# A change to a kernel

A Trainium2 kernel in raw Bass. Each change is traced through the code before it is run; then its result is given, and at the end why.

## The inputs

From the reference program:

~~~python
D_MODEL = 1024
BATCH = 1
SEQ = 256
DEPTH = 2
GRID_W = 64
CTX_LEN = 256
Q_BLOCK = 128
ROPE_BASE = 10000.0
EPS = 1e-6
MLA_HEADS = 8
MLA_NOPE = 64
MLA_ROPE = 32
MLA_QK = MLA_NOPE + MLA_ROPE
MLA_V = 64
MLA_Q_RANK = 384
MLA_KV_RANK = 256
GQA_HEADS = 8
GQA_KV_HEADS = 2
GQA_GROUP = GQA_HEADS // GQA_KV_HEADS
GQA_DIM = 64
FOUR_GROUPS = 4
FOUR_GROUP_DIM = 128
FOUR_WIDTH = FOUR_GROUPS * FOUR_GROUP_DIM
D_FF = 2816
CONV_W = 3
N_BRANCH = 3
KV_COLS = MLA_KV_RANK + MLA_ROPE + 2 * GQA_KV_HEADS * GQA_DIM
Q_COLS = MLA_Q_RANK + GQA_HEADS * GQA_DIM
FOUR_START = KV_COLS + Q_COLS
GATE_START = FOUR_START + FOUR_WIDTH
IN_COLS = GATE_START + N_BRANCH * D_MODEL
A_HEADS = 8
A_HEAD_DIM = 64
A_WIDTH = A_HEADS * A_HEAD_DIM
DILATED_PATTERNS = ((128, 1), (512, 4), (2048, 16))
A_HALF_STEPS = 64
A_BLOCK = 64
REL_BUCKETS = 32
REL_MAX_DISTANCE = 1024
B_HEADS = 4
B_KEY_DIM = 128
B_VAL_DIM = 256
B_K_WIDTH = B_HEADS * B_KEY_DIM
B_V_WIDTH = B_HEADS * B_VAL_DIM
CHUNK = 32
def setup_inputs(seed=0):
    out = dict(first_inputs(seed))
    for name, value in second_inputs(seed + 1).items():
        if name != "x":
            out[name + "_2"] = value
    return out
def setup_inputs(seed=0):
    import zlib
    import numpy as np
    out = dict(_drawn_inputs(seed))
    spreads = {}
    factors = {'ctx': 2.968,
     'b_mod': 3.808,
     'g_norm1': 8.0,
     'g_norm2': 6.056,
     'g_cq': 8.0,
     'g_ckv': 8.0,
     'g_qn_mla': 8.0,
     'g_kn_mla': 8.0,
     'g_qn_gqa': 8.0,
     'g_kn_gqa': 8.0,
     'conv_b': 8.0,
     'gla_gate_up_2': 2.674,
     'gla_gate_bias_2': 7.741,
     'gla_norm_2': 28.764,
     'hgrn_lower_bounds_2': 8.0,
     'hgrn_norm_2': 25.542,
     'rel_bias_2': 8.0}
    for name, (base, spread) in spreads.items():
        noise = np.random.default_rng([zlib.crc32(name.encode()), seed]).standard_normal(out[name].shape)
        drawn = base * np.exp(spread * noise) if base else spread * noise
        out[name] = __import__('jax').numpy.asarray(drawn.astype(out[name].dtype))
    for name, factor in factors.items():
        out[name] = (out[name] * factor).astype(out[name].dtype)
    return out
~~~

## The kernel

This version passes the check below. Parts that the changes do not touch are left out, as marked.

~~~python
from contextlib import ExitStack
import concourse.bass as bass
import numpy as np
from concourse import mybir
F32 = mybir.dt.float32
F32R = mybir.dt.float32r
U32 = mybir.dt.uint32
ALU = mybir.AluOpType
ACT = mybir.ActivationFunctionType
AX = mybir.AxisListType
P = 128
D = 1024
KD = D // P
SEQ = 256
DEPTH = 2
# ... lines 16 to 28 left out
MOD_TILES = MOD // P
# ... lines 30 to 53 left out
COLS = 256
CHUNK8 = KD * COLS
DOWN_ROWS = (6, 6, 5, 5)
AFTER_DOWN = tuple(COLS * k for k in DOWN_ROWS[1:] + (KD,))
OUT_ROWS = 6
GEMM_BANKS = 4
SHEET_ROWS = [109, 88, 109, 88, 52, DEPTH * MOD_TILES, 2 * KD]
T_TAP0, T_TAP1, T_G1, T_G2, T_CKV, T_CQ = 0, 44, 88, 96, 104, 106
T_TAP2, T_CONVB = 0, 44
T_GATE_BIAS, T_GLA, T_HGRN, T_LB = 0, 8, 16, 28
# ... lines 64 to 69 stand in the diff
class Units:
    def __init__(self):
        self.turn, self.made, self.reads = 0, 0, [0] * GEMM_BANKS
        self.loop = None
    def bank(self):
        b = self.turn % GEMM_BANKS
# ... lines 76 to 78 left out
    def event(self):
        self.made += 1
        return self.made_now()
    def made_now(self):
        return self.made if self.loop is None else self.loop[0] * self.loop[1] + self.made
    def reads_now(self, b, back=0):
        n = self.reads[b] - back
        return n if self.loop is None or not self.loop[2][b] else self.loop[0] * self.loop[2][b] + n
    def enter(self, i, banks, events):
        per = [0] * GEMM_BANKS
        for j in range(banks):
            per[(self.turn + j) % GEMM_BANKS] += 1
# ... lines 91 to 97 left out
class Tally:
    def __init__(self, sem):
        self.sem, self.n, self.loop = sem, 0, None
# ... lines 101 to 136 left out
def two_block_kernel(nc, a, out):
    ctx = ExitStack()
    with ctx:
        def sb(name, shape, dt=F32):
            return ctx.enter_context(nc.sbuf_tensor(name, shape, dt))
        def sem(name):
            return ctx.enter_context(nc.semaphore(name))
        pb = [ctx.enter_context(nc.psum_tensor(f"bank{i}", [P, 512], F32)) for i in range(8)]
# ... lines 145 to 151 left out
        sil_c = sb("sil_c", [P, KD, 2])
        mod_t = sb("mod_t", [P, DEPTH, MOD_TILES, 2])
# ... lines 154 to 158 left out
        RAW, SPLIT, ACTS, X = (sum(SIZES[:i]) for i in range(4))
# ... lines 160 to 168 left out
        def rows(n, at, words):
            start, region = [r for r in regions if r[0] <= at][-1]
            return region[0:n, at - start:at - start + words]
        def view(at, *shape):
            return shaped(rows(P, at, int(np.prod(shape))), shape)
# ... lines 174 to 178 left out
            return (rounded(name + "_coarse", at, *shape), rounded(name + "_fine", at + int(np.prod(shape)), *shape))
        raw_w = view(RAW, RING, SLOT)
        w_co, w_fi = parts("weights", SPLIT, PAIRS, SLOT)
        hT = parts("normed", ACTS, KD, 512)
        squares = view(X, 4 * D)
# ... lines 184 to 191 stand in the diff
        diff_sb = rows(HEADS, X + 21136, DIFFS)
        kT = view(SPLIT, 10, 512)
        latq = view(SPLIT + 5120, 3, 512)
        w_uq_sb = view(SPLIT + 6656, 3, 768)
        o_both = rounded("branch_out", X, 4, 2, KD * P).rearrange("p t s (k n) -> p t s k n", k=KD)
# ... lines 197 to 209 left out
        gate_rows = rows(2 * KD, X + 17024, 512)
# ... lines 211 to 238 left out
        lrT = rows(2 * GATE_RANK, X + 24064, SEQ)
        up_sb = shaped(rows(2 * GATE_RANK, X + 16384, 2 * 512), (2, 512))
# ... lines 241 to 250 left out
        gate_dram = nc.dram_tensor("gate_rows", [2 * DEPTH, 2 * KD, P], F32, kind="Internal").ap()
        diff_dram = nc.dram_tensor("bias_by_distance", [HEADS, DIFFS], F32, kind="Internal").ap()
        first_loaded = sem("first_loaded")
        x_loaded, loaded = sem("x_loaded"), sem("loaded")
        landed = [sem(f"weights_landed{i}") for i in range(RING)]
        coarse_ready, fine_ready = sem("coarse_ready"), sem("fine_ready")
# ... lines 257 to 262 stand in the diff
        x_done = sem("x_done")
        roots_ready, xn_ready = sem("roots_ready"), sem("xn_ready")
        h_coarse, h_ready, act_coarse = sem("h_coarse"), sem("h_ready"), sem("act_coarse")
        ukv_loaded, uq_loaded, dft_loaded = sem("ukv_loaded"), sem("uq_loaded"), sem("dft_loaded")
        raw_ready, sq_ready, ssh_ready = sem("raw_ready"), sem("sq_ready"), sem("ssh_ready")
        rsh_ready, nrm_ready = sem("rsh_ready"), sem("nrm_ready")
        scores_done, max_done, exp_done = sem("scores_done"), sem("max_done"), sem("exp_done")
        pT_done, pT_copied, biased = sem("pT_done"), sem("pT_copied"), sem("biased")
        conv_mid, silu_done, m_done = sem("conv_mid"), sem("silu_done"), sem("m_done")
        bias_loaded, up_cleared, up_loaded = sem("bias_loaded"), sem("up_cleared"), sem("up_loaded")
        tri_loaded, ln_loaded, ln_root = sem("tri_loaded"), sem("ln_loaded"), sem("ln_root")
        abs_ready, lng_ready, gate_ready = sem("abs_ready"), sem("lng_ready"), sem("gate_ready")
        d_ready, exps_ready = sem("d_ready"), sem("exps_ready")
        qe_ready, kd_ready, qd_ready = sem("qe_ready"), sem("kd_ready"), sem("qd_ready")
        scan_read, o_sq, y_ready = sem("scan_read"), sem("o_sq"), sem("y_ready")
        f_ready, lb_ready, lb_diff = sem("f_ready"), sem("lb_ready"), sem("lb_diff")
        out_saved = sem("out_saved")
# ... lines 280 to 287 left out
        def _(pe):
# ... lines 289 to 306 left out
            def begin():
                b = u.bank()
                if u.loop is not None or u.reads[b] > 1:
                    pe.wait_ge(bank_read[b], u.reads_now(b, 1))
                return pb[b]
            def end(mm):
                mm.then_inc(gemm_done, 1)
                u.event()
            def evacuated(reads=None):
                for b in range(GEMM_BANKS):
                    if u.reads[b]:
                        pe.wait_ge(bank_read[b], u.reads_now(b) if reads is None else reads[b])
# ... lines 319 to 332 left out
            def transposes(ins, parts_in=P, width=P):
                ps = begin()
                for j, blk in enumerate(ins):
                    w = blk.shape[1]
                    mm = nc.tensor.transpose(ps[0:w, j * width:j * width + parts_in], blk, ident[0:parts_in, 0:parts_in])
                end(mm)
# ... lines 339 to 358 left out
                ps = begin()
                for k in range(k_rows):
                    mm = nc.tensor.matmul(ps[:, 0:n], acts[:, k, t * P:(t + 1) * P], w[:, k, c0:c0 + n],
                                          start=(k == 0), stop=(k == k_rows - 1))
                end(mm)
            def mod_product():
# ... lines 365 to 378 stand in the diff
                    mod_copied.append((b, u.reads[b]))
            def norm(nt, project=False):
                for t in range(nt):
                    seen_next(xn_ready)
                    for half in range(2):
# ... lines 384 to 458 left out
            def heads_loop(heads, score, value, p_sb, pT_sb, keys_of, scores_read, fill, fills, after):
                base = seen[scores_read].n
                seen[scores_read].next(heads)
                for i in range(heads + 3):
                    if i < heads:
# ... lines 464 to 467 left out
                        nc.tensor.matmul(pb[4 + J % 2][:, 0:keys_of(i)[1] * P], q, k, start=True, stop=True).then_inc(scores_done, 1)
                    if 2 <= i < heads + 2:
# ... lines 470 to 473 left out
                        for kt in range(keys_of(i - 2)[1]):
                            mm = nc.tensor.transpose(pb[6 + J % 2][:, kt * P:(kt + 1) * P],
# ... lines 476 to 489 left out
            def gate_transposes():
                evacuated()
                ps = begin()
                for l in range(DEPTH):
                    for use, sec in enumerate((2, 5)):
                        blk = mod_t[:, l, sec * KD:(sec + 1) * KD, :].rearrange("p k s -> p (k s)")
# ... lines 496 to 498 left out
            def fourier(l):
# ... lines 500 to 502 left out
                for j in range(times + 1):
                    if j < times:
                        s, g = divmod(j, FOUR_GROUPS)
                        ps = begin()
                        b = (u.turn - 1) % GEMM_BANKS
# ... lines 508 to 512 left out
                    if j >= 1:
                        b, n = copied[j - 1]
                        pe.wait_ge(bank_read[b], n)
# ... lines 516 to 574 left out
            def ffn_down(l):
                nt = items_of(l)
                made = seen[m_done].n
                with pe.Fori(0, D // COLS) as i:
                    enter_loop(i, nt, 3 + nt, [1] * 4, True)
                    k0, accs = 0, []
                    for part, rows in enumerate(DOWN_ROWS):
                        w = split_weights(rows, COLS)
                        pe.wait_ge(m_done, made + k0 + rows)
                        for t in range(nt):
                            if part == 0:
                                accs.append(begin())
                            mm = token_rows(accs[t][:, 0:COLS], mT_parts, k0, t, w, rows, COLS, part == 0, part == 3)
                            if part == 3:
                                end(mm)
                        if part < 3:
                            end(mm)
                        k0 += rows
# ... lines 593 to 598 stand in the diff
                mod_product()
            pe.wait_ge(loaded, 16 * OTHER_LOADS)
# ... lines 601 to 607 stand in the diff
                norm(4, project=True)
                project(l)
                latents(l)
                heads_prep(l)
                attend(l)
                if l == 0:
# ... lines 614 to 727 left out
            for grp in range(2):
                v = vb[:, :, grp * 512:(grp + 1) * 512]
                for d in range(2):
# ... lines 731 to 734 left out
                    scan_out(d, B_VAL, v, pb[6:8], chained)
# ... lines 736 to 758 left out
        def _(act):
# ... lines 760 to 771 left out
            def take():
                b = u.bank()
                act.wait_ge(gemm_done, u.event())
                return b, pb[b]
            def skip(n=1):
                for _ in range(n):
                    u.bank()
                    u.event()
            def read(ins, b):
                ins.then_inc(bank_read[b], 1)
# ... lines 782 to 786 left out
            def evacuated():
                for b in range(GEMM_BANKS):
                    if u.reads[b]:
                        act.wait_ge(bank_read[b], u.reads_now(b))
            def seen_next(s, by=1):
                act.wait_ge(s, seen[s].next(by))
            def copy_out(dst, m=P, n=512):
                b, ps = take()
                read(nc.scalar.copy(dst, ps[0:m, 0:n]), b)
# ... lines 796 to 821 left out
            def norm(l, second, nt, updates):
# ... lines 823 to 826 left out
                nc.scalar.activation(small[:, 4:4 + nt], small[:, 0:nt], ACT.Sqrt, scale=1.0 / D,
                                     bias=eps[:, 0:1]).then_inc(roots_ready, 1)
# ... lines 829 to 832 left out
                for t in range(nt):
# ... lines 834 to 836 left out
                    for k in range(4):
                        m = nc.scalar.activation(affine[:, t % 2, k, :], ps[:, k * P:(k + 1) * P], ACT.Identity,
                                                 scale=mod_gain[:, l, second, k, t // 2:t // 2 + 1],
                                                 bias=mod_t[:, l, 3 * KD * second + k, t // 2:t // 2 + 1])
# ... lines 841 to 843 left out
                    act.wait_ge(bank_read[b], u.reads_now(b))
# ... lines 845 to 867 left out
            def latents(l):
# ... lines 869 to 879 left out
                nc.scalar.activation(small[:, 24:28], small[:, 16:20], ACT.Sqrt, scale=1.0 / KV_RANK,
                                     bias=eps[:, 0:1]).then_inc(roots_ready, 1)
                nc.scalar.activation(small[:, 28:28 + full], small[:, 20:20 + full], ACT.Sqrt, scale=1.0 / Q_RANK,
                                     bias=eps[:, 0:1]).then_inc(roots_ready, 1)
# ... lines 884 to 891 left out
            def heads_prep(l):
# ... lines 893 to 896 left out
                def roots_of(which, kind):
# ... lines 898 to 900 left out
                    nc.scalar.activation(small[:, 16 + 8 * which:16 + 8 * which + heads], small[:, 8 * which:8 * which + heads],
                                         ACT.Sqrt, scale=scale, bias=eps[:, e:e + 1]).then_inc(rsh_ready, 1)
# ... lines 903 to 914 left out
                for s, (kind, t) in enumerate(tiles):
# ... lines 916 to 926 left out
                    if s + 1 < len(tiles):
                        if tiles[s + 1][0] == "k":
                            skip(2)
                        else:
                            act.wait_ge(nrm_ready, finished + 2 * s + 1)
                            for half in range(2):
                                copy_out(raw[:, half * 384:(half + 1) * 384], n=384)
# ... lines 934 to 946 left out
            def heads_loop(heads, p_sb, pT_sb, keys_of, s_in, fill, fills, after):
                made = []
                for i in range(heads + 2):
                    if i < heads:
# ... lines 951 to 955 left out
                        src = pb[4 + J % 2][:, 0:nk] if s_in is None else s_in[:, J % 2, 0:nk]
                        nc.scalar.activation(p_sb[:, J % 2, 0:nk], src, ACT.Exp, bias=small[:, 48 + J % 4:49 + J % 4],
                                             accum_out=small[:, 52 + J % 4:53 + J % 4]).then_inc(exp_done, 1)
                    if i >= 2:
# ... lines 960 to 964 left out
                        nc.scalar.copy(pT_sb[:, J % 2, 0:nk], pb[6 + J % 2][:, 0:nk]).then_inc(pT_copied, 1)
                    if i in fills:
                        fill()
                    if i >= 2:
                        skip()
                        made.append(u.made)
                        after(i - 2)
            def fourier(l):
                times = items_of(l) // 2 * FOUR_GROUPS
                for j in range(times + 1):
                    if j < times:
                        b, ps = take()
                        read(nc.scalar.copy(pr[:, j % 2, :], ps[:, :]), b)
# ... lines 978 to 980 left out
            def merge(l):
                n = items_of(l) * P
                act.wait_ge(gates_saved, 16)
                with act.Fori(0, KD // 2) as i:
# ... lines 985 to 987 left out
                    for f in range(2):
                        split(SLOT, 4)
                        for br in range(3):
                            if br == 2:
                                u.event()
                                split(SLOT, 3)
                            b, ps = take()
                            b1 = (u.turn - 4) % GEMM_BANKS
                            act.wait_ge(bank_read[b1], u.reads_now(b1))
                            read(nc.scalar.activation(sg[:, br, 0:n], ps[:, 0:n], ACT.Sigmoid), b)
                        skip(3)
                    for c in (u, ring, coarse):
                        c.leave(KD // 2)
            def mix_out(l):
                for c in range(D // COLS):
                    split(CHUNK8)
                    skip(items_of(l))
            def ffn_up(l):
                ns = items_of(l) // 2
                n = items_of(l) * P
                def middle(acc, j, c):
                    b, ps = take()
                    nc.scalar.activation(acc[:, j, 0:n], ps[:, 0:n], ACT.Identity,
                                         scale=cols[:, 2 * l, bass.ds(c + T_TAP1, 1)],
                                         bias=cols[:, 2 * l + 1, bass.ds(c + T_CONVB, 1)]).then_inc(conv_mid, 1)
                    return b, u.reads_now(b)
                def pair(f, used):
# ... lines 1015 to 1018 left out
                    for j, (b, v) in enumerate(taps):
                        act.wait_ge(bank_read[b], v)
# ... lines 1021 to 1035 left out
            def ffn_down(l):
                nt = items_of(l)
                with act.Fori(0, D // COLS) as i:
# ... lines 1039 to 1041 left out
                    for part in range(4):
                        split(AFTER_DOWN[part])
                        if part < 3:
                            u.event()
                    skip(nt)
# ... lines 1047 to 1049 left out
            copy_out(cols[:, C_SHEET, 0:2 * KD], n=2 * KD)
            evacuated()
            nc.scalar.activation(sil_c[:, :, :], cols[:, C_SHEET, 0:2 * KD].rearrange("p (s k) -> p k s", s=2),
                                 ACT.Silu).then_inc(silu_ready, 1)
            act.wait_ge(x_loaded, 32)
            squares_of_x(4)
            skip(FIRST_MOD)
# ... lines 1057 to 1063 stand in the diff
                project(l)
                act.wait_ge(diff_saved, 16)
                latents(l)
                heads_prep(l)
                attend(l)
                if l == 0:
                    mod_chunk(last=True)
                    skip()
# ... lines 1072 to 1085 left out
            def features(func, dst, scale=1.0, following=CHUNK8):
                split(following)
                for j in range(2):
                    b, ps = take()
                    read(nc.scalar.activation(dst(j), ps[:, 0:SEQ], func, scale=scale), b)
            def tokens(dst):
                split(CHUNK8)
                for t in range(2):
                    copy_out(dst[:, t, :], n=COLS)
            def scan_scores():
                b, ps = take()
                read(nc.scalar.copy(kdt[:, :, :], ps[:, :].rearrange("p (k t) -> p k t", k=2 * GROUP)), b)
                skip()
            exps = [0]
            def exponentials(d, unit):
# ... lines 1101 to 1105 left out
                nc.scalar.activation(inv, mid, ACT.Exp, scale=-unit).then_inc(exps_ready, 1)
                nc.scalar.activation(last, last, ACT.Exp, scale=unit).then_inc(exps_ready, 1)
                nc.scalar.activation(ebl[:, d, :], ends, ACT.Exp, scale=unit).then_inc(exps_ready, 1)
                act.wait_ge(exps_ready, n + 1)
                nc.scalar.activation(mid, mid, ACT.Exp, scale=unit).then_inc(exps_ready, 1)
                act.wait_ge(exps_ready, n + 3)
                nc.scalar.activation(run, run, ACT.Exp, scale=unit).then_inc(exps_ready, 1)
            def scan_norm(V, banks, scale):
# ... lines 1114 to 1124 left out
                read(nc.scalar.activation(rsd, ps[:, :], ACT.Sqrt, scale=1.0 / V, bias=eps[:, 3:4]), b)
                seen[y_ready].next()
            def mixer_out(following):
                for c in range(D // COLS):
                    if c > 0:
                        split(OUT_ROWS * COLS)
                    u.event()
# ... lines 1132 to 1135 left out
                    skip(2)
            def layer_norm():
                for t in range(2):
                    seen_next(ln_root)
                    nc.scalar.activation(small[:, 80 + t:81 + t], small[:, 73 + 2 * t:74 + 2 * t], ACT.Sqrt,
                                         bias=eps[:, 3:4]).then_inc(roots_ready, 1)
            turn_x()
            split(CHUNK8)
            copy_out(lrT, 2 * GATE_RANK, SEQ)
# ... lines 1145 to 1149 left out
            skip(2 * B_HEADS)
            for d in range(2):
# ... lines 1152 to 1159 left out
                nc.scalar.activation(zt, zt, ACT.Ln, bias=1.0).then_inc(abs_ready, 1)
# ... lines 1161 to 1170 left out
            def turned_out(i):
                if i % HEADS == HEADS - 1:
                    skip()
# ... lines 1174 to 1178 left out
            for grp in range(2):
                for d in range(2):
# ... lines 1181 to 1183 left out
                    skip(CHUNKS - 1)
# ... lines 1185 to 1188 left out
                scan_norm(B_VAL, pb[6:8], 1.0)
# ... lines 1190 to 1211 left out
            for g in range(C_GROUPS):
# ... lines 1213 to 1217 left out
                skip(CHUNKS - 1)
# ... lines 1219 to 1224 left out
                skip(CHUNKS - 1)
# ... lines 1226 to 1231 left out
                scan_norm(C_DIM, [pb[6 + g % 2]], C_DIM ** -0.5)
# ... lines 1233 to 1235 left out
        def _(dve):
# ... lines 1237 to 1243 left out
            def take():
                b = u.bank()
                dve.wait_ge(gemm_done, u.event())
                return b, pb[b]
            def skip(n=1):
                for _ in range(n):
                    u.bank()
                    u.event()
            def read(ins, b):
                ins.then_inc(bank_read[b], 1)
# ... lines 1254 to 1258 left out
            def link(ins):
                step(ins)
                settle()
            def evacuated():
                for b in range(GEMM_BANKS):
                    if u.reads[b]:
                        dve.wait_ge(bank_read[b], u.reads_now(b))
            def seen_next(s, by=1):
                dve.wait_ge(s, seen[s].next(by))
            def copy_out(dst, m=P, n=512):
                b, ps = take()
                read(nc.vector.tensor_copy(dst, ps[0:m, 0:n]), b)
# ... lines 1271 to 1276 left out
            def fine_of(acts, k0, k, t0, t):
                b, ps = take()
                seen_next(act_coarse)
                read(nc.vector.tensor_tensor(acts[1][:, k0:k0 + k, t0:t0 + t],
                                             ps[:, 0:k * t].rearrange("p (k t) -> p k t", k=k),
                                             acts[0][:, k0:k0 + k, t0:t0 + t].bitcast(F32), ALU.subtract), b)
            def split_here(parts, src):
                link(nc.vector.tensor_copy(parts[0], src))
# ... lines 1285 to 1291 stand in the diff
            def mod_out(unit, l, c, n):
                b, ps = made(unit)
# ... lines 1294 to 1300 stand in the diff
                noted[0] += 1
                return units if last else units + [later()]
            def mod_chunk(units=None, last=False):
                units = units or mod_units(last)
                if filled[0] > FIRST_MOD:
                    mod_out(units[0], *divmod(filled[0] - 1, MOD_CHUNKS), 1)
                if not last:
# ... lines 1308 to 1314 stand in the diff
                return nc.vector.scalar_tensor_tensor(out=mod_gain[:, l, second, :, :], in0=mod_t[:, l, sec * KD:(sec + 1) * KD, :],
                                                      scalar=1.0, in1=gain, op0=ALU.add, op1=ALU.mult)
            def norm(l, second, nt):
                seen_next(roots_ready)
                link(nc.vector.reciprocal(small[:, 8:8 + nt], small[:, 4:4 + nt]))
                used = []
# ... lines 1321 to 1330 left out
                if not second:
                    fine(CHUNK8)
                    skip()
            def norm_out(l, t, second, used):
                skip()
                b, ps = take()
                used.append(u.made)
                if t >= 1 and not second:
                    skip()
                for k in range(4, 8):
                    m = nc.vector.tensor_scalar(affine[:, t % 2, k, :], ps[:, (k - 4) * P:(k - 3) * P],
                                                mod_gain[:, l, second, k, t // 2:t // 2 + 1],
                                                mod_t[:, l, 3 * KD * second + k, t // 2:t // 2 + 1], ALU.mult, ALU.add)
                    if k < 7:
                        step(m)
                read(m, b)
                dve.wait_ge(bank_read[b], u.reads_now(b))
                settle()
                at = slice(t * P, (t + 1) * P)
                link(nc.vector.tensor_copy(hT[0][:, 4:8, at], affine[:, t % 2, 4:8, :]))
# ... lines 1351 to 1353 left out
            def project(l):
                full = items_of(l)
                for c in range(COLS, AT_GATE, COLS):
# ... lines 1357 to 1359 left out
                    for t in range(4):
                        m = n if t < full else min(n, KV_COLS - c)
                        if m > 0 and t % 2 == 1:
                            copy_out(proj[:, t, c:c + m], n=m)
                        elif m > 0:
                            skip()
            def latents(l):
# ... lines 1367 to 1370 left out
                link(nc.vector.reciprocal(small[:, 60:60 + full], small[:, 28:28 + full]))
                used = []
                def turned(t):
                    skip()
                    if t < full:
# ... lines 1376 to 1381 left out
                        read(m, b)
# ... lines 1383 to 1396 left out
            def heads_prep(l):
                tiles = prep_tiles(l)
                def sums_of(which, kind):
                    heads, d = (GQA_HEADS_OF[kind], GQA_DIM) if which else (HEADS, MLA_QK)
                    seen_next(sq_ready)
                    nc.vector.tensor_reduce(small[:, 8 * which:8 * which + heads],
                                            nrm[which][:, 0:heads * d].rearrange("p (h d) -> p h d", h=heads),
                                            AX.X, ALU.add).then_inc(ssh_ready, 1)
                def finish(which, kind, t):
# ... lines 1406 to 1413 left out
                    link(nc.vector.reciprocal(small[:, 64:64 + heads], small[:, 16 + 8 * which:16 + 8 * which + heads]))
                    rr = small[:, 64:64 + heads].rearrange("p (h o) -> p h o", o=1).to_broadcast([P, heads, d])
                    gb = gain.rearrange("p (o d) -> p o d", o=1).to_broadcast([P, heads, d])
                    link(nc.vector.tensor_tensor(out, src, rr, ALU.mult))
                    m = nc.vector.tensor_tensor(out, out, gb, ALU.mult)
                    if t < 2:
                        link(m)
# ... lines 1421 to 1426 left out
                        link(nc.vector.tensor_tensor(rb, part, table(1), ALU.mult))
                        step(nc.vector.tensor_tensor(part[:, :, 0, :], ra[:, :, 0, :], rb[:, :, 1, :], ALU.subtract))
                        m = nc.vector.tensor_tensor(part[:, :, 1, :], ra[:, :, 1, :], rb[:, :, 0, :], ALU.add)
                    m.then_inc(nrm_ready, 1)
                rv = raw.rearrange("p (h d) -> p h d", h=8)
                def raw_keys(t, units):
                    for half, unit in enumerate(units):
                        b, ps = made(unit)
# ... lines 1435 to 1437 left out
                        read(nc.vector.tensor_copy(proj[:, t, at:at + 256].rearrange("p (h d) -> p h d", h=4),
# ... lines 1439 to 1441 left out
                products = [later() for _ in range(2)]
                chunk = None
                for s, (kind, t) in enumerate(tiles):
                    if kind == "k":
                        raw_keys(t, products)
                    if s:
                        finish(1, *tiles[s - 1])
                        skip(-(-GQA_HEADS_OF[tiles[s - 1][0]] // 4))
# ... lines 1450 to 1452 left out
                    if s + 1 < len(tiles):
                        products = [later() for _ in range(2)]
# ... lines 1455 to 1474 left out
            def heads_loop(heads, keys_of, dst, bias, fill, fills, after):
                for i in range(heads + 3):
                    if i < heads:
# ... lines 1478 to 1480 left out
                        src = pb[4 + J % 2][:, 0:keys_of(i)]
                        if bias is not None:
                            if i >= 2:
                                dve.wait_ge(exp_done, J - 2)
                            nc.vector.scalar_tensor_tensor(out=s_sb[:, J % 2, :], in0=src, scalar=A_DIM ** -0.5, in1=bias(i),
                                                           op0=ALU.mult, op1=ALU.add).then_inc(biased, 1)
# ... lines 1487 to 1489 left out
                        nc.vector.tensor_reduce(small[:, 48 + J % 4:49 + J % 4], src, AX.X, ALU.max,
                                                negate=True).then_inc(max_done, 1)
                    if i >= 3:
                        b, ps = take()
                        J = n_max[0] - 3 if i < heads else n_max[0] - (heads + 2 - i)
                        link(nc.vector.reciprocal(small[:, 84 + J % 4:85 + J % 4], small[:, 52 + J % 4:53 + J % 4]))
                        read(nc.vector.tensor_scalar(dst(i - 3), ps[:, 0:64],
# ... lines 1497 to 1500 left out
            def fourier(l):
                times = items_of(l) // 2 * FOUR_GROUPS
                for j in range(times + 1):
                    if j < times:
                        skip()
# ... lines 1506 to 1508 left out
            def merge(l):
                n = items_of(l) * P
                with dve.Fori(0, KD // 2) as i:
# ... lines 1512 to 1514 left out
                    for f in range(2):
                        fine(SLOT)
                        sigmoids = []
                        for br in range(3):
                            b = u.bank()
                            u.event()
                            sigmoids.append((b, u.reads_now(b)))
                        u.event()
                        fine(SLOT)
                        y = y_sum[:, f, 0:n]
                        for br in range(3):
                            b, ps = take()
                            dve.wait_ge(bank_read[sigmoids[br][0]], sigmoids[br][1])
                            dst = tmp[:, br - 1, 0:n] if br else y
                            read(nc.vector.tensor_tensor(dst, sg[:, br, 0:n], ps[:, 0:n], ALU.mult), b)
                            dve.wait_ge(bank_read[b], u.reads_now(b))
                            if br:
                                link(nc.vector.tensor_tensor(y, y, dst, ALU.add))
# ... lines 1533 to 1537 left out
            def add_to_x(use, t, c, s, b, ps, k):
                gates, pieces = gate_b[use], piece[use]
                read(nc.vector.tensor_tensor(pieces[:, k % 2, :], ps[:, 0:COLS], gates[:, s, bass.ds(c, COLS)], ALU.mult), b)
                dve.wait_ge(bank_read[b], u.reads_now(b))
                xs = x_tok[:, t, bass.ds(c, COLS)]
                nc.vector.tensor_tensor(xs, xs, pieces[:, k % 2, :], ALU.add).then_inc(x_done, 1)
# ... lines 1544 to 1552 left out
            def ffn_up(l):
                ns = items_of(l) // 2
                n = items_of(l) * P
                def taps(f, acc, j):
# ... lines 1557 to 1560 left out
                    link(nc.vector.scalar_tensor_tensor(out=a_s[:, :, 1:SEQ], in0=u_s[:, :, 0:SEQ - 1],
                                                        scalar=cols[:, 2 * l, bass.ds(f + T_TAP0, 1)],
                                                        in1=a_s[:, :, 1:SEQ], op0=ALU.mult, op1=ALU.add))
                    read(nc.vector.scalar_tensor_tensor(out=a_s[:, :, 0:SEQ - 1], in0=u_s[:, :, 1:SEQ],
                                                        scalar=cols[:, 2 * l + 1, bass.ds(f + T_TAP2, 1)],
                                                        in1=a_s[:, :, 0:SEQ - 1], op0=ALU.mult, op1=ALU.add), b)
                    return b
                def pair(f):
# ... lines 1569 to 1572 left out
                    for j in range(2):
                        b = taps(f + j + KF, conv_v, j)
                        dve.wait_ge(bank_read[b], u.reads_now(b))
# ... lines 1576 to 1592 left out
            def ffn_down(l):
                nt = items_of(l)
                with dve.Fori(0, D // COLS) as i:
                    u.enter(i, nt, 3 + nt)
                    coarse.enter(i, 4)
                    for part in range(4):
                        fine(AFTER_DOWN[part])
                        if part < 3:
                            u.event()
                    dve.wait_ge(gates_loaded, 16 * GATE_LOADS[2 * l + 1])
                    for t in range(nt):
                        b, ps = take()
                        add_to_x(1, t, i * COLS, t // 2, b, ps, t)
                    for c in (u, coarse):
# ... lines 1607 to 1622 stand in the diff
            read(nc.vector.tensor_copy(diff_sb, ps[0:HEADS, 0:DIFFS]), b)
            dve.wait_ge(bank_read[b], u.reads_now(b))
            dve.wait_ge(loaded, 16 * OTHER_LOADS)
            nc.vector.tensor_tensor(diff_sb, diff_sb, lncount_sb, ALU.add).then_inc(diff_ready, 1)
            dve.wait_ge(x_loaded, 32)
            for l in range(DEPTH):
# ... lines 1629 to 1635 left out
                if l == 0:
                    mod_chunk(last=True)
                    copy_out(gate_rows, 2 * KD)
# ... lines 1639 to 1654 left out
            link(nc.vector.memset(resets, 1.0))
# ... lines 1656 to 1660 left out
            def chunk(following=CHUNK8, units=2):
                fine(following)
                skip(units)
            scans = [0]
            def decays(d, g):
# ... lines 1666 to 1669 left out
                if d == 0:
                    link(nc.vector.tensor_tensor_scan(run, resets, g, 0.0, ALU.mult, ALU.add))
                else:
                    link(nc.vector.tensor_tensor_scan(run[:, ::-1], resets, g[:, ::-1], 0.0, ALU.mult, ALU.add))
# ... lines 1674 to 1683 left out
            def scan_scores(d):
                skip()
                b, ps = take()
                mask = tri[:, d, :].rearrange("p (o t) -> p o t", o=1).to_broadcast([P, 2 * GROUP, P])
                read(nc.vector.copy_predicated(sTm[:, d, :, :], mask, ps[:, :].rearrange("p (k t) -> p k t", k=2 * GROUP)), b)
            def scan_states(d, V, scan):
                dve.wait_ge(exps_ready, 5 * scan + 3)
                for s, c in enumerate(chunk_order(d)[:-1]):
                    b, ps = take()
                    n = GROUP * V
                    if s == 0:
                        read(nc.vector.tensor_copy(states[:, 0, 0:n], ps[:, 0:n]), b)
                    else:
                        for h in range(GROUP):
                            m = nc.vector.scalar_tensor_tensor(out=states[:, s, h * V:(h + 1) * V],
                                                               in0=states[:, s - 1, h * V:(h + 1) * V],
                                                               scalar=ebl[:, d, h * CHUNKS + c:h * CHUNKS + c + 1],
                                                               in1=ps[:, h * V:(h + 1) * V], op0=ALU.mult, op1=ALU.add)
                            if h < GROUP - 1:
                                step(m)
                        read(m, b)
                    dve.wait_ge(bank_read[b], u.reads_now(b))
            def roots():
                b = u.bank()
                u.event()
                return b, u.reads_now(b)
            def scan_norm(V, f0, gain0, gates, root):
                nv = V // P
                units = GROUP * nv
                dve.wait_ge(bank_read[root[0]], root[1])
                link(nc.vector.reciprocal(rsd, rsd))
# ... lines 1715 to 1726 left out
            def mixer_out(following):
                for c in range(D // COLS):
                    if c > 0:
                        fine(OUT_ROWS * COLS)
                    u.event()
# ... lines 1732 to 1735 left out
                    for t in range(2):
                        b, ps = take()
                        xs = x_tok[:, t, c * COLS:(c + 1) * COLS]
                        read(nc.vector.scalar_tensor_tensor(out=xs, in0=xs, scalar=DEEPNORM_ALPHA, in1=ps[:, 0:COLS],
                                                            op0=ALU.mult, op1=ALU.add), b)
# ... lines 1741 to 1745 left out
            def layer_norm(l):
                settle()
                dve.wait_ge(ln_loaded, 32 * (l + 1))
                for t in range(2):
                    nc.vector.bn_aggr(small[:, 72 + 2 * t:74 + 2 * t], small[:, 16 + 12 * t:28 + 12 * t]).then_inc(ln_root, 1)
                    seen_next(roots_ready)
                    link(nc.vector.reciprocal(small[:, 82 + t:83 + t], small[:, 80 + t:81 + t]))
                    xs = x_tok[:, t, :]
                    link(nc.vector.tensor_scalar(xs, xs, small[:, 72 + 2 * t:73 + 2 * t], small[:, 82 + t:83 + t],
                                                 ALU.subtract, ALU.mult))
                    link(nc.vector.tensor_tensor(xs, xs, lnb[:, 0, :], ALU.mult))
                    nc.vector.tensor_tensor(xs, xs, lnb[:, 1, :], ALU.add).then_inc(x_done, 1)
# ... lines 1758 to 1773 left out
            def turned_out(i):
# ... lines 1775 to 1779 left out
                dve.wait_ge(bank_read[b], u.reads_now(b))
# ... lines 1781 to 1821 left out
            def forget(g):
                c = c_in[g % 2]
                evacuated()
                for d in range(2):
# ... lines 1826 to 1830 left out
                    nc.vector.tensor_scalar(c[:, C_K + d, :], c[:, C_G + d, :], -1.0, 1.0, ALU.mult, ALU.add).then_inc(f_ready, 1)
# ... lines 1832 to 1875 left out
        def _(pool):
# ... lines 1877 to 1880 left out
            def rows(sheet, at, ap, n):
                load(sheets[at:at + n, sheet, :], ap.rearrange("(k p) -> k p", p=P))
# ... lines 1883 to 1986 left out
        def _(sp):
# ... lines 1988 to 2017 left out
            for l in range(DEPTH):
# ... lines 2019 to 2040 left out
                rows = np.cumsum((0,) + DOWN_ROWS).tolist()
# ... lines 2042 to 2113 left out
~~~

## The check

Each version is built for the chip and then run in the instruction-level simulator with its race detector on. The run must end, and the outputs must be finite and agree with the reference within bounds. A version can fail by a data race, a semaphore race, a deadlock, NaN or inf, wrong values, a read of memory that it has not written, or a refusal by the build. The simulator fills memory that was never written with NaN and refuses most reads of bytes that still belong to an earlier tile.

## Change 1, to the kernel above

~~~diff
--- before.py
+++ after.py
@@ -64,6 +64,8 @@
 C_SHEET = len(SHEET_ROWS) - 1
 FIRST_MOD = 2 * D // COLS
 MOD_CHUNKS = MOD // COLS
+MOD_STRIPS = 4
+MOD_ROWS = 32 * (MOD_STRIPS - 1) + 2
 MOD_FILLS = [16 * t + i for t in range(4) for i in (1, 3, 6, 8, 11, 13)]
 FIRST_LOADS, OTHER_LOADS = 3, 35
 X_UPDATES = 48
@@ -184,8 +186,8 @@
         xn = view(X + 4096, 2, D)
         affine = view(X + 6144, 2, KD, P)
         sheets = view(X + 16000, len(SHEET_ROWS), P)
-        first_rows = rows(2, X + 8192, 2 * D)
-        mod_row = rows(2, X + 24192, COLS)
+        first_rows = rows(MOD_ROWS, X + 8192, 2 * D)
+        mod_row = rows(MOD_ROWS, X + 24192, COLS)
         onehot_sb = rows(BUCKETS, X + 20096, DIFFS)
         rel_sb = rows(BUCKETS, X + 20608, HEADS)
         lncount_sb = rows(HEADS, X + 20624, DIFFS)
@@ -257,6 +259,7 @@
         gemm_done = sem("gemm_done")
         bank_read = [sem(f"bank_read{i}") for i in range(GEMM_BANKS)]
         dve_done, act_done = sem("dve_done"), sem("act_done")
+        banks_cleared = sem("banks_cleared")
         silu_ready, diff_ready, diff_saved = sem("silu_ready"), sem("diff_ready"), sem("diff_saved")
         mid_ready, mid_coarse = sem("mid_ready"), sem("mid_coarse")
         mod_ready, gates_saved, gates_loaded = sem("mod_ready"), sem("gates_saved"), sem("gates_loaded")
@@ -365,14 +368,16 @@
                 w = weights()[:, 0:CHUNK8].rearrange("p (k n) -> p k n", k=KD)
                 ps = begin()
                 for k in range(KD):
-                    mm = nc.tensor.matmul(ps[0:2, 0:COLS], sil_c[:, k, :], w[:, k, :], start=(k == 0), stop=(k == KD - 1))
+                    strip = 32 * (k % MOD_STRIPS)
+                    mm = nc.tensor.matmul(ps[strip:strip + 2, 0:COLS], sil_c[:, k, :], w[:, k, :],
+                                          start=(k < MOD_STRIPS), stop=(k >= KD - MOD_STRIPS))
                 end(mm)
                 release()
             mod_copied = []
             def mod_chunk(last=False):
                 if mod_copied:
                     pe.wait_ge(bank_read[mod_copied[-1][0]], mod_copied[-1][1])
-                    transposes([mod_row[:, m * P:(m + 1) * P] for m in range(2)], parts_in=2, width=2)
+                    transposes([mod_row[:, m * P:(m + 1) * P] for m in range(2)], parts_in=MOD_ROWS)
                 if not last:
                     mod_product()
                     b = (u.turn - 1) % GEMM_BANKS
@@ -593,6 +598,7 @@
                     leave_loop(D // COLS)
                 seen[m_done].next(KF)
             pe.wait_ge(first_loaded, 16 * FIRST_LOADS)
+            pe.wait_ge(banks_cleared, GEMM_BANKS)
             transposes([sheets[0:2 * KD, C_SHEET, :]], parts_in=2 * KD)
             pe.wait_ge(silu_ready, 1)
             for _ in range(FIRST_MOD):
@@ -601,7 +607,8 @@
             for s in range(C_SHEET):
                 transposes([sheets[0:SHEET_ROWS[s], s, :]], parts_in=SHEET_ROWS[s])
             evacuated()
-            transposes([first_rows[:, m * P:(m + 1) * P] for m in range(2 * FIRST_MOD)], parts_in=2, width=2)
+            for c in range(FIRST_MOD // 2):
+                transposes([first_rows[:, m * P:(m + 1) * P] for m in range(4 * c, 4 * c + 4)], parts_in=MOD_ROWS)
             ps = begin()
             end(nc.tensor.matmul(ps[0:HEADS, 0:DIFFS], rel_sb, onehot_sb, start=True, stop=True))
             for l in range(DEPTH):
@@ -1057,7 +1064,7 @@
             [ring.next() for _ in range(FIRST_MOD)]
             for s in range(C_SHEET):
                 copy_out(cols[:, s, 0:SHEET_ROWS[s]], n=SHEET_ROWS[s])
-            skip(2)
+            skip(FIRST_MOD // 2 + 1)
             updates = 0
             for l in range(DEPTH):
                 norm(l, 0, 4, updates)
@@ -1285,7 +1292,7 @@
                 return nc.vector.tensor_tensor(parts[1], src, parts[0].bitcast(F32), ALU.subtract)
             def later():
                 b = u.bank()
-                return b, u.event()
+                return b, u.event(), u.reads_now(b)
             def made(unit):
                 dve.wait_ge(gemm_done, unit[1])
                 return unit[0], pb[unit[0]]
@@ -1294,7 +1301,10 @@
                 at = slice(2 * c, 2 * (c + n))
                 bias = cols[:, 5, l * MOD_TILES + 2 * c:l * MOD_TILES + 2 * (c + n)]
                 bias = bias.rearrange("p (m s) -> p m s", s=1).to_broadcast([P, 2 * n, 2])
-                read(nc.vector.tensor_tensor(mod_t[:, l, at, :], ps[:, 0:4 * n].rearrange("p (m s) -> p m s", s=2), bias, ALU.add), b)
+                strips = ps[:, 0:2 * n * P].rearrange("p (m j r) -> p m r j", m=2 * n, j=MOD_STRIPS)[:, :, 0:2, :]
+                read(nc.vector.tensor_reduce(mod_t[:, l, at, :], strips, AX.X, ALU.add), b)
+                dve.wait_ge(bank_read[b], unit[2])
+                link(nc.vector.tensor_tensor(mod_t[:, l, at, :], mod_t[:, l, at, :], bias, ALU.add))
             filled, noted = [FIRST_MOD], [FIRST_MOD]
             def mod_units(last=False):
                 units = [later()] if noted[0] > FIRST_MOD else []
@@ -1308,7 +1318,7 @@
                     slots[0] += 1
                     filled[0] += 1
                     b, ps = made(units[-1])
-                    read(nc.vector.tensor_copy(mod_row, ps[0:2, 0:COLS]), b)
+                    read(nc.vector.tensor_copy(mod_row, ps[0:MOD_ROWS, 0:COLS]), b)
             def gains(l, second):
                 sec, g = (4, T_G2) if second else (1, T_G1)
                 gain = cols[:, 2 * l, g:g + KD].rearrange("p (k s) -> p k s", s=1).to_broadcast([P, KD, 2])
@@ -1607,16 +1617,19 @@
                         c.leave(D // COLS)
                 n_x[0] += (D // COLS - 1) * nt
                 slots[0] += 4 * (D // COLS - 1)
+            for b in range(GEMM_BANKS):
+                nc.vector.memset(pb[b][:, 0:COLS], 0.0).then_inc(banks_cleared, 1)
             for j, e in enumerate((EPS, MLA_QK * EPS, GQA_DIM * EPS, LN_EPS)):
                 step(nc.vector.memset(eps[:, j:j + 1], e))
             nc.vector.memset(small[:, 95:96], 0.0).then_inc(mid_ready, 1)
             skip()
             for c in range(FIRST_MOD):
                 slots[0] += 1
-                copy_out(first_rows[:, c * COLS:(c + 1) * COLS], 2, COLS)
+                copy_out(first_rows[:, c * COLS:(c + 1) * COLS], MOD_ROWS, COLS)
             skip(C_SHEET)
             evacuated()
-            mod_out(later(), 0, 0, FIRST_MOD)
+            for c in range(0, FIRST_MOD, 2):
+                mod_out(later(), 0, c, 2)
             evacuated()
             gains(0, 0).then_inc(mod_ready, 1)
             b, ps = take()
~~~

### Trace

1. Hunks in order.
- Constants MOD_STRIPS = 4 and MOD_ROWS = 98.
- first_rows and mod_row grow from 2 to 98 partitions at the same offsets.
- New semaphore banks_cleared.
- mod_product writes four PSUM strips. mod_chunk on PE transposes 98 rows at width 128.
- PE waits banks_cleared at the start. The first_rows transposes become four units.
- ACT skips 5 units instead of 2.
- later() returns three values.
- mod_out reduces strips, waits bank_read, then adds the bias in place in mod_t.
- mod_row and first_rows copies take 98 rows. DVE clears four banks. Four mod_out calls replace one.

2. Strips: `strip = 32 * (k % MOD_STRIPS)` with KD = 8. k=0 goes to partitions 0:2, k=3 to 96:98, k=4 to 0:2 again, k=7 to 96:98. `start=(k < MOD_STRIPS)` is true for k = 0..3, once in each quadrant. Does the start at k=1 destroy k=0's partial? The Trainium skill's PSUM page says first_mm clears bits over the bank in the written quadrants only, so each strip is its own group. k=4..7 then add. Stops at k=4..7 have no effect on data. Output starts 0/32/64/96 are legal column tiles, and different column tiles may share a bank. All eight matmuls use the full K, so there are no differing row tiles.

3. Unwritten rows: the copy reads `ps[0:MOD_ROWS, 0:COLS]`, including partitions 2..31, 34..63 and 66..95. Who wrote them? `nc.vector.memset(pb[b][:, 0:COLS], 0.0)` covers banks 0..3, columns 0:256, all partitions. It is fp32, legal for DVE in PSUM. PE waits `banks_cleared, GEMM_BANKS` = 4 before its first PSUM write, and four increments arrive. The first transpose fills bank 0 columns 0:16, and the eight products take banks 1,2,3,0,1,2,3,0. Stale rows are finite. Later they hold other GEMM output, which the visible code gives no reason to think nonfinite.

4. Transposes of first_rows: c=0 takes m=0..3, c=1 takes 4..7, c=3 takes 12..15. Each writes columns j*128 to j*128+98, the last ending at 482, inside 512. mod_out with n=2 views 512 columns as m=4, j=4, r=32 and keeps r 0:2. The highest column used is 3*128+96+1 = 481, which is written. Element m*128+32j+r is the transposed row 32j+r, so the sum over j rebuilds the product. With n=1, 256 columns and m=2 work the same way. Output [P,4,2] matches mod_t's slice 2c:2c+4.

5. Unit counts: PE has four transposes plus the rel matmul, 5 units. ACT does `skip(FIRST_MOD // 2 + 1)` = 5. DVE does four later() calls, then take(). They agree, so bank rotation stays aligned.

6. Space: do the taller buffers collide? Both views start at partition 0 and keep their columns. Every printed view through rows also starts at partition 0, so any column overlap already existed on partitions 0:2. lrT overlaps mod_row's columns, but it belongs to the second block. first_rows spans X+8192..10240, after affine's end at X+8192. Views in lines left out cannot be checked.

7. later(): `return b, u.event(), u.reads_now(b)`. made() indexes 0 and 1, so the extra item is harmless at printed callers. The captured count is that of this unit's own read, because bank() has already counted it. `dve.wait_ge(bank_read[b], unit[2])` follows the reduce that increments it, so no deadlock. The next writer of the bank waits on the same count.

8. mod_row reuse: PE waits the bank_read of the copy before transposing mod_row. DVE waits that transpose's gemm_done in mod_out before the next copy. Ordered both ways.

9. Who learns that mod_t is complete? Before, the single tensor_tensor wrote the biased value and carried `read(..., b)`, so bank_read meant mod_t was final. Now bank_read is on the tensor_reduce, and the bias add goes through `link(...)`, a DVE-side step and settle. At startup, `gains(0, 0).then_inc(mod_ready, 1)` follows the linked adds, so consumers through mod_ready are safe.

10. The other reader is PE's gate_transposes: `evacuated()`, `ps = begin()`, then `blk = mod_t[:, l, sec * KD:(sec + 1) * KD, :]` for l in 0..1 and sec in (2, 5). Its printed waits are only on bank_read. DVE's side at the end of layer 0's attention is `mod_chunk(last=True)` followed by `copy_out(gate_rows, 2 * KD)`.

11. Run the last chunk. With all chunks filled, filled = 48, and divmod(47, 24) = (1, 23), so `at` is tiles 46:48 of layer 1. Section 5 covers tiles 40..47, so l=1, sec=5 reads them. DVE sequence: wait for the mod_row transpose, reduce with bank_read + 1, wait, bias add into tiles 46:48. PE sequence: mod_row transpose, evacuated() satisfied by the reduce's increment, then transpose mod_t. Both the add and the PE transpose are released by the same increment.

12. Does anything else order them? begin() waits for an older count on another bank. The add's dve_done increment is waited on by DVE only in printed lines. DVE's next cross-engine act, copy_out, waits for the gate transposes, so it cannot signal beforehand. Lines 496 to 498 are left out; with the loop header and blk before them, they hold the transpose, and the diff adds no wait there. The add reads and writes bytes PE reads, with no edge between them.

13. Forecast. Arithmetic, strip layout, PSUM bits, counts and shapes hold. The finding is the moved completion signal: the in-place bias add in mod_t is unordered with PE's gate transposes. The detector should report it on every schedule; unbiased gate values would be the consequence only if the race went unreported. The first failure is expected to be a data race on mod_t.

Verdict before the run: it fails with a data race (chance of passing: 10 in 100).

### Result

The version failed with a data race.

~~~text
RaceCondition: Single-core race (core 0)
READ(mod_t) without proper synchronization with prior op WRITE(mod_t) which is DVE instruction #537, but this READ is only synchronized with DVE instructions through #536.
Prior Instruction I-14609 : DVE TensorTensor wait:S[bank_read3]>=66 out=[dt.float32@mod_t_set+188:[[192, 128], [1, 4]]] in=[dt.float32@mod_t_set+188:[[192, 128], [1, 4]], dt.float32@cols_set+639:[[763, 128], [1, 2], [0, 2]]] op=AluOpType.add  update:S[dve_done]++1
Current Instruction I-2678 :  PE Matmult out=[dt.float32@bank0_set+384:[[512, 16], [1, 128]]] in=[dt.float32@ident_set:[[128, 128], [1, 128]], dt.float32@mod_t_set+176:[[192, 128], [1, 16]]] start_tensor_calc=True stop_tensor_calc=True is_transpose=True tile_size=(128, 32) tile_position=(0, 0)  update:S[gemm_done]++1
~~~

## Trying a fix

Step 11 found this fault. DVE #537 is the bias add into tiles 46:48 of layer 1 (`mod_t+188`); PE I-2678 reads 16 words from `+176`. `evacuated()` covers only #536, the reduce. The final add must carry `bank_read`, which also restores other readers' old meaning of that count.

~~~diff
--- before.py
+++ after.py
@@ -1303,7 +1303,6 @@
                 bias = bias.rearrange("p (m s) -> p m s", s=1).to_broadcast([P, 2 * n, 2])
                 strips = ps[:, 0:2 * n * P].rearrange("p (m j r) -> p m r j", m=2 * n, j=MOD_STRIPS)[:, :, 0:2, :]
-                read(nc.vector.tensor_reduce(mod_t[:, l, at, :], strips, AX.X, ALU.add), b)
-                dve.wait_ge(bank_read[b], unit[2])
-                link(nc.vector.tensor_tensor(mod_t[:, l, at, :], mod_t[:, l, at, :], bias, ALU.add))
+                link(nc.vector.tensor_reduce(mod_t[:, l, at, :], strips, AX.X, ALU.add))
+                read(nc.vector.tensor_tensor(mod_t[:, l, at, :], mod_t[:, l, at, :], bias, ALU.add), b)
             filled, noted = [FIRST_MOD], [FIRST_MOD]
             def mod_units(last=False):
~~~

`link` finishes the reduce before the add, and the add then makes the single `bank_read` increment, so PE's wait covers both the bank's release and the final `mod_t`. Counts are unchanged; the old wait must go, since it would precede its own increment. Readers of `mod_t` regain the original kernel's signal. A left-out view colliding with the taller buffers, or a value fault after this point, remains a small risk. Chance of passing: 90 in 100.

The patched version passed the check.

The run confirms that the moved increment passes the whole check; the patched version was not run on a chip. The patch cures the fault and keeps every strip of the change. It gives up releasing the bank before the bias add, and leaves the third item of `later()` unused. The try's "must carry `bank_read`" is too strict: a wait in PE for a count that the add raises on another semaphore would also order the two. That `link` waits for the reduce rests on the bodies of `step` and `settle`, which are left out.

## Why change 1 failed

The rule comes from the code and the message: a wait for an increment orders the reader after the instruction that makes it, and by itself after no later one. Before the change, one `tensor_tensor` both read the bank and wrote the biased `mod_t`, and it carried `read(..., b)`, so each wait on `bank_read` covered both.

On a chip the hazard is real: the overview page of the Trainium skill has engines running independently, ordered only by semaphores, so PE could transpose unbiased or half-written gate values. How often it would lose the race is not run.

The trace in hindsight. Steps 9 to 12 decided it and hold: they followed the moved `read` to the last chunk and named the two accesses that the message reports.

Step 11's order of the `mod_row` transpose before `gate_transposes` rests on left-out lines of PE, though DVE's printed order agrees, and step 7's "bank() has already counted it" rests on the left-out body of `bank`. Step 3's claim about later stale rows was an assumption.

The patched version keeps the strips, the 98-row copies, the clears and the unit counts, so the doubts of steps 2 to 6 are settled for the simulator.

To carry over. When one instruction whose increment stands for more than one thing, here a freed PSUM bank and a finished result, is split in two, check which of the two carries the increment, and list each reader that used it as proof that the result was finished.
